# Shorter RMSNorm chains: sum of squares split between GpSimd and ScalarE, PLE mean-square issued earlier, conv LayerNorm mean moved forward

A Trainium2 kernel in raw Bass, reviewed for correctness before it was run.

## The reference

~~~python
import math
import jax, jax.numpy as jnp
from jax import lax
import numpy as np
D_MODEL = 1024
BATCH = 1
SEQ = 256
DEPTH = 2
CHUNK = 64
WINDOW = 128
N_HEADS = 16
N_KV_HEADS = 4
HEAD_DIM = 64
GQA_GROUP = N_HEADS // N_KV_HEADS
ATTN_WIDTH = N_HEADS * HEAD_DIM
KV_WIDTH = N_KV_HEADS * HEAD_DIM
CONV_CH = 1024
CONV_WIDTH = 31
SC_CH = 1024
SC_WIDTH = 3
N_BRANCH = 3
FFN_HIDDEN = int(math.ceil(8 * D_MODEL / 3 / 256)) * 256
PLE_DIM = 256
N_BUCKETS = 32
MAX_DISTANCE = 128
EPS = 1e-6
NEG_INF = -1e30
IN_SPLITS = [ATTN_WIDTH, KV_WIDTH, KV_WIDTH, 2 * CONV_CH, SC_CH, SC_CH, SC_CH, N_BRANCH * D_MODEL]
IN_COLS = sum(IN_SPLITS)
kernel_name = "hybrid_gated_swa_conformer_shortconv_trunk"
def rmsnorm(x, g):
    x32 = x.astype(jnp.float32)
    y = x32 * lax.rsqrt(jnp.mean(x32 * x32, axis=-1, keepdims=True) + EPS)
    return (y * g.astype(jnp.float32)).astype(x.dtype)
def layernorm(x, g, b):
    x32 = x.astype(jnp.float32)
    mu = jnp.mean(x32, axis=-1, keepdims=True)
    var = jnp.mean(jnp.square(x32 - mu), axis=-1, keepdims=True)
    y = (x32 - mu) * lax.rsqrt(var + EPS)
    return (y * g.astype(jnp.float32) + b.astype(jnp.float32)).astype(x.dtype)
def t5_bucket(rel):
    half = N_BUCKETS // 2
    exact = half // 2
    ret = jnp.where(rel > 0, half, 0)
    n = jnp.abs(rel)
    large = exact + (jnp.log(jnp.maximum(n, 1).astype(jnp.float32) / exact)
                     / math.log(MAX_DISTANCE / exact) * (half - exact)).astype(jnp.int32)
    large = jnp.minimum(large, half - 1)
    return ret + jnp.where(n < exact, n, large)
def band_rel_bias(table):
    i = jnp.arange(CHUNK)[:, None]
    j = jnp.arange(2 * CHUNK)[None, :]
    rel = j - CHUNK - i
    bias = table[t5_bucket(rel)]
    bias = jnp.transpose(bias, (2, 0, 1)).astype(jnp.float32)
    return bias.reshape(N_KV_HEADS, GQA_GROUP, CHUNK, 2 * CHUNK)
def window_attention(q, k, v, sinks, bias):
    b, s, _ = q.shape
    nc = s // CHUNK
    q = q.reshape(b, nc, CHUNK, N_KV_HEADS, GQA_GROUP, HEAD_DIM)
    k = k.reshape(b, nc, CHUNK, N_KV_HEADS, HEAD_DIM)
    v = v.reshape(b, nc, CHUNK, N_KV_HEADS, HEAD_DIM)
    def band(t):
        prev = jnp.pad(t, ((0, 0), (1, 0), (0, 0), (0, 0), (0, 0)))[:, :-1]
        return jnp.concatenate([prev, t], axis=2)
    kb, vb = band(k), band(v)
    logits = jnp.einsum('bnigrd,bnjgd->bngrij', q, kb).astype(jnp.float32) * (HEAD_DIM ** -0.5)
    logits = logits + bias
    valid = (jnp.arange(nc)[:, None] > 0) | (jnp.arange(2 * CHUNK)[None, :] >= CHUNK)
    logits = jnp.where(valid[None, :, None, None, None, :], logits, NEG_INF)
    sink_col = jnp.broadcast_to(
        sinks.astype(jnp.float32).reshape(N_KV_HEADS, GQA_GROUP)[None, None, :, :, None, None],
        logits.shape[:-1] + (1,))
    probs = jax.nn.softmax(jnp.concatenate([logits, sink_col], axis=-1), axis=-1)[..., :-1]
    out = jnp.einsum('bngrij,bnjgd->bnigrd', probs.astype(vb.dtype), vb)
    return out.reshape(b, s, ATTN_WIDTH)
def causal_dwconv(x, w):
    kw, c = w.shape
    return lax.conv_general_dilated(
        x, w[:, None, :].astype(x.dtype), window_strides=(1,), padding=[(kw - 1, 0)],
        dimension_numbers=('NWC', 'WIO', 'NWC'), feature_group_count=c)
def setup_inputs(seed: int = 0) -> dict:
    key = jax.random.key(seed)
    ks = jax.random.split(key, 24)
    f32 = jnp.float32
    def nrm(k, shape, scale):
        return jax.random.normal(k, shape, f32) * scale
    def gain(k, shape):
        return 1.0 + 0.05 * jax.random.normal(k, shape, f32)
    L = DEPTH
    return {
        "x": jax.random.normal(ks[0], (BATCH, SEQ, D_MODEL), f32),
        "p": jax.random.normal(ks[1], (L, BATCH, SEQ, PLE_DIM), f32),
        "rel_table": nrm(ks[2], (N_BUCKETS, N_HEADS), 0.5),
        "norm_mix": gain(ks[3], (L, D_MODEL)),
        "w_in": nrm(ks[4], (L, D_MODEL, IN_COLS), D_MODEL ** -0.5),
        "attn_sinks": nrm(ks[5], (L, N_HEADS), 0.5),
        "w_attn_out": nrm(ks[6], (L, ATTN_WIDTH, D_MODEL), ATTN_WIDTH ** -0.5),
        "conv_dw": nrm(ks[7], (L, CONV_WIDTH, CONV_CH), CONV_WIDTH ** -0.5),
        "conv_dw_bias": nrm(ks[8], (L, CONV_CH), 0.02),
        "conv_ln_gain": gain(ks[9], (L, CONV_CH)),
        "conv_ln_bias": nrm(ks[10], (L, CONV_CH), 0.02),
        "w_conv_out": nrm(ks[11], (L, CONV_CH, D_MODEL), CONV_CH ** -0.5),
        "sc_conv": nrm(ks[12], (L, SC_WIDTH, SC_CH), SC_WIDTH ** -0.5),
        "w_sc_out": nrm(ks[13], (L, SC_CH, D_MODEL), SC_CH ** -0.5),
        "w_mix_out": nrm(ks[14], (L, D_MODEL, D_MODEL), D_MODEL ** -0.5),
        "norm_ffn": gain(ks[15], (L, D_MODEL)),
        "w_ffn_gate": nrm(ks[16], (L, D_MODEL, FFN_HIDDEN), D_MODEL ** -0.5),
        "w_ffn_up": nrm(ks[17], (L, D_MODEL, FFN_HIDDEN), D_MODEL ** -0.5),
        "w_ffn_down": nrm(ks[18], (L, FFN_HIDDEN, D_MODEL), FFN_HIDDEN ** -0.5),
        "w_ple": nrm(ks[19], (L, PLE_DIM, D_MODEL), PLE_DIM ** -0.5),
        "norm_ple": gain(ks[20], (L, D_MODEL)),
        "w_ple_gate": nrm(ks[21], (L, D_MODEL, D_MODEL), D_MODEL ** -0.5),
        "norm_final": gain(ks[22], (D_MODEL,)),
    }
def reference(x, p, rel_table, norm_mix, w_in, attn_sinks, w_attn_out, conv_dw, conv_dw_bias,
              conv_ln_gain, conv_ln_bias, w_conv_out, sc_conv, w_sc_out, w_mix_out, norm_ffn,
              w_ffn_gate, w_ffn_up, w_ffn_down, w_ple, norm_ple, w_ple_gate, norm_final):
    b, s, d = x.shape
    bias = band_rel_bias(rel_table)
    offs = np.cumsum(IN_SPLITS)[:-1].tolist()
    for i in range(DEPTH):
        h = rmsnorm(x, norm_mix[i])
        proj = h @ w_in[i]
        q, k, v, cglu, sc_b, sc_c, sc_h, gates = jnp.split(proj, offs, axis=-1)
        y_a = window_attention(q, k, v, attn_sinks[i], bias) @ w_attn_out[i]
        ca, cb = jnp.split(cglu, 2, axis=-1)
        c = ca * jax.nn.sigmoid(cb)
        c = causal_dwconv(c, conv_dw[i]) + conv_dw_bias[i]
        c = jax.nn.silu(layernorm(c, conv_ln_gain[i], conv_ln_bias[i]))
        y_b = c @ w_conv_out[i]
        y_c = (sc_b * causal_dwconv(sc_c * sc_h, sc_conv[i])) @ w_sc_out[i]
        g = jax.nn.sigmoid(gates.reshape(b, s, N_BRANCH, d))
        mix = g[:, :, 0] * y_a + g[:, :, 1] * y_b + g[:, :, 2] * y_c
        x = x + mix @ w_mix_out[i]
        h2 = rmsnorm(x, norm_ffn[i])
        x = x + (jax.nn.silu(h2 @ w_ffn_gate[i]) * (h2 @ w_ffn_up[i])) @ w_ffn_down[i]
        gate = jax.nn.sigmoid(rmsnorm(x, norm_ple[i]) @ w_ple_gate[i])
        x = x + (p[i] @ w_ple[i]) * gate
    return rmsnorm(x, norm_final)
_drawn_inputs = setup_inputs
def setup_inputs(seed=0):
    import zlib
    import numpy as np
    out = dict(_drawn_inputs(seed))
    spreads = {}
    factors = {'attn_sinks': 8.0, 'conv_dw_bias': 3.298, 'conv_ln_bias': 7.046, 'norm_ple': 5.539}
    for name, (base, spread) in spreads.items():
        noise = np.random.default_rng([zlib.crc32(name.encode()), seed]).standard_normal(out[name].shape)
        drawn = base * np.exp(spread * noise) if base else spread * noise
        out[name] = __import__('jax').numpy.asarray(drawn.astype(out[name].dtype))
    for name, factor in factors.items():
        out[name] = (out[name] * factor).astype(out[name].dtype)
    return out
~~~

## The kernel before

This version passed the check below.

Parts that the change does not touch are left out, as marked.

~~~python
from contextlib import ExitStack
import numpy as np
import concourse.bass as bass
from concourse import mybir
F32 = mybir.dt.float32
F32R = mybir.dt.float32r
ACT = mybir.ActivationFunctionType
ALU = mybir.AluOpType
AX_X = mybir.AxisListType.X
P = 128
D_MODEL = 1024
SEQ = 256
DEPTH = 2
CHUNK = 64
N_HEADS = 16
N_KV_HEADS = 4
HEAD_DIM = 64
CONV_WIDTH = 31
SC_WIDTH = 3
FFN_HIDDEN = 2816
PLE_DIM = 256
N_BUCKETS = 32
MAX_DISTANCE = 128
EPS = 1e-6
NEG_INF = -1e30
DT = D_MODEL // P
FT = FFN_HIDDEN // P
PT = PLE_DIM // P
QT = N_HEADS * HEAD_DIM // P
KT = N_KV_HEADS * HEAD_DIM // P
TB = SEQ // P
CPAD = CONV_WIDTH - 1
SPAD = SC_WIDTH - 1
BPC = 16
RING = 4
RAW_RING = 2
BANKS = 4
FA = 12
FB = FT - FA
SECTIONS = [("cglu", 2 * DT, DT), ("qkv", 2 * KT + QT, DT), ("sc", 3 * DT, DT), ("attn_out", 2 * DT, DT),
# ... lines 41 to 49 left out
STRIPS, CHUNKS = _s, _b // BPC
assert CHUNKS % RING == 0 and STRIPS % BANKS == 0
USES = STRIPS // BANKS
G_MIX, G_FFN, G_PLE, CONV_B, LN_G, LN_B = (DT * i for i in range(6))
SC_W = 6 * DT
CONV_W = SC_W + SC_WIDTH * DT
NPRM = CONV_W + CONV_WIDTH * DT
REL = 2 * SEQ // 2 + CHUNK
KEYS = P + CHUNK
POOL_ROUNDS = [(2, 3), (4,)]
DVE_ROUNDS = [(0, 1), (5, 6), (7,)]
POOL_TILE, POOL_TILES = 2, 3
POOL_STEPS = POOL_TILES * (2 * CONV_WIDTH - 1)
DVE_TAPS = [(_t, _e, _k) for _round in DVE_ROUNDS for _k in range(CONV_WIDTH) for _e, _t in enumerate(_round)]
MEAN_AT, VAR_AT = 3, 5
TAPS = (6, 6, 1, 2, 6, 6)
UNITS = 5 * DT + FT + DT
def build(nc, x, p, wstream, prm, gfin, nsinks, table, onehot, ident, out):
    ctx = ExitStack()
    with ctx:
        def sb(name, shape, dt=F32):
            return ctx.enter_context(nc.sbuf_tensor(name, shape, dt))
        def sem(name):
            return ctx.enter_context(nc.semaphore(name))
        psum = [ctx.enter_context(nc.psum_tensor(f"bank{i}", [P, 512], F32)) for i in range(8)]
        w_raw = sb("w_raw", [P, RAW_RING, BPC * P])
        w_hi = sb("w_hi", [P, RING, BPC * P], F32R)
        w_lo = sb("w_lo", [P, RING, BPC * P], F32R)
# ... lines 78 to 83 left out
        sq = sb("sq", [P, 2, SEQ])
        sqsum = sb("sqsum", [P, SEQ])
        rstd = sb("rstd", [P, SEQ])
        gated = sb("gated", [P, 2, SEQ])
        prod = sb("prod", [P, 2, SEQ])
        part = hf[:, 2:4, :]
        ple_gates = [gated[:, 0, :], gated[:, 1, :], prod[:, 0, :], prod[:, 1, :]]
        cv = sb("cv", [P, DT, CPAD + SEQ])
        cacc = sb("cacc", [P, 2, SEQ])
        pacc = sb("pacc", [P, 2, SEQ])
        ptmp = sb("ptmp", [P, 2, SEQ])
        mu = sb("mu", [P, SEQ])
        z = sb("z", [P, 2, SPAD + SEQ])
        zacc = sb("zacc", [P, 2, SEQ])
        qm = sb("qm", [P, DT, SEQ])
        kk = sb("kk", [P, KT, SEQ])
        vv = part
        v_tok = sb("v_tok", [P, TB, KT * P])
        bias = sb("bias", [P, N_HEADS, KEYS])
        probs = sb("probs", [P, 2, 2, P + SEQ])
        probs_t = sb("probs_t", [P, 2, P + SEQ])
        o_tok = sb("o_tok", [P, TB, P])
        smx = sb("smx", [P, 2, TB, 2])
        snm = sb("snm", [P, 2, TB, 2])
        ssk = sb("ssk", [P, 2, TB, 2])
# ... lines 109 to 123 left out
        rel_dram = nc.dram_tensor("rel_bias_by_distance", (N_HEADS, REL), F32, kind="Internal").ap()
        rel_rows = nc.dram_tensor("rel_bias_rows", (N_HEADS, P, REL), F32, kind="Internal").ap()
# ... lines 126 to 209 left out
        def _(sp):
            for k in range(2):
                sp.dma_start(xs[:, k * DT // 2:(k + 1) * DT // 2, :], x[:, k * DT // 2:(k + 1) * DT // 2, :]).then_inc(x_in[k], 16)
            for n in range(RAW_RING):
                sp.dma_start(w_raw[:, n, :], wstream[n]).then_inc(raw_loaded[n], 16)
# ... lines 215 to 218 left out
            for k in range(4):
                sp.wait_ge(out_ready, 2 * k + 2)
                sp.dma_start(out[:, 2 * k:2 * k + 2, :], xs[:, 2 * k:2 * k + 2, :]).then_inc(out_stored, 16)
            sp.wait_ge(out_stored, 4 * 16)
        @block.tensor
        def _(pe):
            def mm3(bank, blk, hi, lo, first, last):
# ... lines 226 to 230 left out
                return nc.tensor.matmul(o, wl, hi, start=False, stop=last, skip_group_check=True)
            def strip(L, s, blk, src, ktiles, ds=0, dc=0, ready=None):
                hi, lo, t0 = src
                bank = s % BANKS
                pe.wait_ge(bank_read[bank], L * USES + ds + s // BANKS + 1)
                for k in range(ktiles):
                    if (blk + k) % BPC == 0 or k == 0:
                        pe.wait_ge(lo_ready, L * CHUNKS + dc + (blk + k) // BPC + 1)
                    if ready is not None:
                        ready(k)
                    mm = mm3(bank, blk + k, hi[:, t0 + k, :], lo[:, t0 + k, :], k == 0, k == ktiles - 1)
                mm.then_inc(strip_done, 1)
            def strip_quad(L, s, blk, ready, ds=0, dc=0):
                for k in range(DT):
                    ready(k)
                    for e in range(4):
                        if k == 0:
                            pe.wait_ge(bank_read[(s + e) % BANKS], L * USES + ds + (s + e) // BANKS + 1)
                        if k == 0 and e % 2 == 0:
                            pe.wait_ge(lo_ready, L * CHUNKS + dc + blk // BPC + e // 2 + 1)
                        mm = mm3((s + e) % BANKS, blk + e * DT + k, h_hi[:, k, :], h_lo[:, k, :], k == 0, k == DT - 1)
                        if k == DT - 1:
                            mm.then_inc(strip_done, 1)
            h_src = (h_hi, h_lo, 0)
            def h_tile(L, n):
                def ready(k):
                    pe.wait_ge(hlo_ready, (L * 3 + n) * DT + k + 1)
                return ready
            def mean_square(q):
                pe.wait_ge(sqsum_ready, q + 1)
                nc.tensor.matmul(psum[4][:, 0:SEQ], ones[:, :], sqsum[:, :], start=True, stop=False)
                pe.wait_ge(sq_ready, q + 1)
                nc.tensor.matmul(psum[4][:, 0:SEQ], ones[:, :], sq[:, 1, :],
                                 start=False, stop=True).then_inc(ms_ready, 1)
            pe.wait_ge(tab_in, 32)
            nc.tensor.matmul(psum[5][0:N_HEADS, 0:REL], tab[:, :], hot, start=True, stop=True).then_inc(rel_made, 1)
            pe.wait_ge(consts_set, 1)
            with pe.Fori(0, DEPTH) as L:
                mean_square(L * 3)
                strip_quad(L, 0, 0, h_tile(L, 0))
                for s in range(4, 2 * DT):
                    strip(L, s, DT * s, h_src, DT)
                for s in range(2 * KT + QT):
                    strip(L, S0["qkv"] + s, BPC * C0["qkv"] + DT * s, h_src, DT)
                def v_transpose():
                    for b in range(TB):
                        for t in range(KT):
                            if b == 0:
                                wait_read(pe, L, S0["qkv"] + KT + t, (S0["qkv"] + KT + t) % BANKS)
                            mm = nc.tensor.transpose(psum[6][:, b * KT * P + t * P:b * KT * P + (t + 1) * P],
                                                     vv[:, t, b * P:(b + 1) * P], idt[:, :])
                    mm.then_inc(vt_done, 1)
                def scores(t):
                    s = S0["qkv"] + 2 * KT + t
                    wait_read(pe, L, s, s % BANKS)
                    for e in range(2):
                        rows = slice(e * HEAD_DIM, (e + 1) * HEAD_DIM)
                        if t > 0:
                            pe.wait_ge(s_added, L * 2 * QT + 2 * (t - 1) + e + 1)
                        nc.tensor.matmul(psum[4 + e][:, 0:P], qm[rows, t, 0:P], kk[rows, t // 4, 0:P],
                                         start=True, stop=True)
                        nc.tensor.matmul(psum[4 + e][:, P:P + KEYS], qm[rows, t, P:SEQ], kk[rows, t // 4, CHUNK:SEQ],
                                         start=True, stop=True).then_inc(s_done, 1)
                def probs_transpose(t):
                    for e in range(2):
                        pe.wait_ge(exp_done, L * 2 * QT + 2 * t + e + 1)
                        if e == 0 and t > 0:
                            pe.wait_ge(o_ready, L * QT + t)
                        if e == 0 and t == 0:
                            pe.wait_ge(vtok_ready, L + 1)
                        if e == 1 and t > 1:
                            pe.wait_ge(attn_lo, L * QT + t - 1)
                        for c in range(3):
                            mm = nc.tensor.transpose(psum[6 + e][:, c * P:(c + 1) * P],
                                                     probs[:, t % 2, e, c * P:(c + 1) * P], idt[:, :])
                        mm.then_inc(pt_done, 1)
                def weigh_values(t):
                    g = 2 * (t // 4)
                    pe.wait_ge(pt_copied, L * 2 * QT + 2 * t + 2)
                    pe.wait_ge(vtok_ready, L + 1)
                    for e in range(2):
                        v = slice((g + e) * HEAD_DIM, (g + e + 1) * HEAD_DIM)
# ... lines 313 to 315 left out
                        mm = nc.tensor.matmul(o[1], probs_t[:, e, 2 * P:3 * P], v_tok[:, 1, v], start=False, stop=True)
                    mm.then_inc(pv_done, 1)
                def out_transpose(t):
                    pe.wait_ge(o_ready, L * QT + t + 1)
                    if t == QT - 1:
                        pe.wait_ge(attn_lo, L * QT + t)
                    for b in range(TB):
                        mm = nc.tensor.transpose(psum[7][:, b * P:(b + 1) * P], o_tok[:, b, :], idt[:, :])
                    mm.then_inc(ot_done, 1)
                if True:
                    v_transpose()
                    for j in range(C0["attn_out"] - C0["sc"]):
# ... lines 328 to 336 left out
                        strip(L, S0["sc"] + 2 * j + 1, BPC * (C0["sc"] + j) + DT, h_src, DT)
                def branch(name, i, src, ready, js=range(RING)):
                    for j in js:
                        s, blk = S0[name] + 2 * j, BPC * (C0[name] + j)
                        strip(L, s, blk, h_src, DT, ds=2 * i, dc=RING * i)
                        strip(L, s + 1, blk + DT, src, DT, ds=2 * i, dc=RING * i,
                              ready=ready if j == 0 else None)
                def tiles_ready(sm, base):
                    return lambda k: pe.wait_ge(sm, base + k + 1)
                with pe.Fori(0, 2) as i:
                    branch("attn_out", i, (act_hi, act_lo, 0), tiles_ready(attn_lo, L * QT))
                sc_src = (act_hi, act_lo, DT)
                branch("sc_out", 0, sc_src, tiles_ready(sc_lo, L * DT), js=range(MEAN_AT))
                pe.wait_ge(csum_step, L * 2 * (DT - 1) + DT - 1)
                nc.tensor.matmul(psum[4][:, 0:SEQ], ones[:, :], sqsum[:, :], start=True, stop=True).then_inc(cmean_done, 1)
                branch("sc_out", 0, sc_src, None, js=range(MEAN_AT, VAR_AT))
                pe.wait_ge(csum_step, L * 2 * (DT - 1) + 2 * (DT - 1))
                nc.tensor.matmul(psum[4][:, 0:SEQ], ones[:, :], sqsum[:, :], start=True, stop=True).then_inc(cvar_done, 1)
                branch("sc_out", 0, sc_src, None, js=range(VAR_AT, DT))
                with pe.Fori(0, 2) as i:
                    branch("conv_out", i, (act_hi, act_lo, 0), tiles_ready(conv_lo, L * DT))
                def plain(name, n, ktiles, src, ready):
                    for m in range(n):
                        strip(L, S0[name] + m, BPC * C0[name] + m * ktiles, src, ktiles, ready=ready if m == 0 else None)
# ... lines 361 to 367 left out
                for j in range(2, RING):
                    ffn_chunk("ffn_a", j)
                with pe.Fori(1, FA // RING) as i:
                    for j in range(RING):
                        ffn_chunk("ffn_a", j, ds=2 * i, dc=RING * i)
                plain("down_a", DT, FA, (act_hi, act_lo, 0), tiles_ready(ffn_lo, L * FT))
                with pe.Fori(0, FB // RING) as i:
                    for j in range(RING):
                        ffn_chunk("ffn_b", j, ds=2 * i, dc=RING * i)
                for j in range(FB // RING * RING, FB):
                    ffn_chunk("ffn_b", j)
                plain("down_b", DT, FB, (act_hi, act_lo, 0), tiles_ready(ffn_lo, L * FT + FA))
                plain("ple", DT, PT, (act_hi, act_lo, FA), lambda k: pe.wait_ge(p_lo, L + 1))
                mean_square(L * 3 + 2)
                strip_quad(L, S0["ple_gate"], BPC * C0["ple_gate"], h_tile(L, 2))
                for m in range(4, DT):
                    strip(L, S0["ple_gate"] + m, BPC * C0["ple_gate"] + DT * m, h_src, DT)
            mean_square(3 * DEPTH)
        @block.scalar
        def _(act):
            act.dma_start(tab[:, :], table).then_inc(tab_in, 16)
            act.dma_start(hot, onehot).then_inc(tab_in, 16)
            act.dma_start(prms[:, :, :], prm).then_inc(prm_in, 16)
            act.dma_start(idt[:, :], ident).then_inc(idt_in, 16)
            act.dma_start(sinks[:, :, :], nsinks).then_inc(sinks_in, 16)
            act.dma_start(gfs[:, :], gfin).then_inc(sinks_in, 16)
            def copy(o, i, **kw):
                return nc.scalar.activation(o, i, ACT.Identity, **kw)
            def round_chunk(L, n, after=None, dc=0, dn=0):
                act.wait_ge(raw_loaded[n % RAW_RING],
                            (L * (CHUNKS // RAW_RING) + dn // RAW_RING + n // RAW_RING + 1) * 16 if isinstance(dn, int)
                            else (L * (CHUNKS // RAW_RING) + dn + n // RAW_RING + 1) * 16)
                if after is not None:
                    act.wait_ge(strip_done, L * STRIPS + after)
                copy(w_hi[:, n % RING, :], w_raw[:, n % RAW_RING, :]).then_inc(hi_ready, 1)
            def square_last(q):
                nc.scalar.activation(sq[:, 1, :], xs[:, DT - 1, :], ACT.Square).then_inc(sq_ready, 1)
            def root(q):
                act.wait_ge(ms_ready, q + 1)
                nc.scalar.activation(rstd[:, :], psum[4][:, 0:SEQ], ACT.Sqrt, bias=eps[:, :]).then_inc(std_ready, 1)
            def round_h(q):
                for t in range(DT):
                    act.wait_ge(hf_ready, q * DT + t + 1)
                    copy(h_hi[:, t, :], hf[:, t % 4, :]).then_inc(hhi_ready, 1)
            for k in range(2):
                act.wait_ge(x_in[k], 16)
                half = slice(k * DT // 2, (k + 1) * DT // 2)
                nc.scalar.activation(qm[:, half, :], xs[:, half, :], ACT.Square).then_inc(sq0_ready, 1)
            act.wait_ge(prm_in, 16)
            act.wait_ge(consts_set, 2)
            act.wait_ge(rel_made, 1)
            copy(rel_bias, psum[5][0:N_HEADS, 0:REL]).then_inc(rel_copied, 1)
            round_chunk(0, 0)
            root(0)
            round_chunk(0, 1)
            round_h(0)
            for n in range(RAW_RING, RING):
                round_chunk(0, n)
            with act.Fori(0, DEPTH) as L:
                def after_chunk(c, i=0):
                    if c + RING >= CHUNKS:
                        with act.If(L < DEPTH - 1):
# ... lines 430 to 475 left out
                def round_attn(t):
                    act.wait_ge(ot_done, L * QT + t + 1)
                    copy(act_hi[:, t, :], psum[7][:, 0:SEQ]).then_inc(attn_hi, 1)
                def round_sc(t):
                    g = S0["sc"] + 3 * t + 2
                    wait_read(act, L, g, g % BANKS)
                    copy(act_hi[:, DT + t, :], prod[:, t % 2, :]).then_inc(sc_hi, 1)
                for j in range(C0["attn_out"] - C0["sc"]):
                    after_chunk(C0["sc"] + j - 1)
# ... lines 485 to 500 left out
                def dev_squares(t):
                    act.wait_ge(dev_ready, L * DT + t + 1)
                    if t >= 2:
                        act.wait_ge(csum_step, L * 2 * (DT - 1) + DT - 1 + max(1, t - 2))
                    nc.scalar.activation(sq[:, t % 2, :], cv[:, t, CPAD:], ACT.Square).then_inc(csq_ready, 1)
                def conv_silu(t):
                    act.wait_ge(cz_ready, L * DT + t + 1)
# ... lines 508 to 513 left out
                    act.wait_ge(csilu_ready, L * DT + t + 1)
                    copy(act_hi[:, t, :], hf[:, t % 2, :]).then_inc(conv_hi, 1)
                for j in range(DT):
                    branch_gates("attn_out", 2 * DT, j,
                                 S0["attn_out"] + 2 * (j - 2) + 1 if j >= 2 else S0["sc"] + 3 * (DT - 2 + j) + 1)
                for j in range(DT):
                    branch_gates("sc_out", 3 * DT, j, S0["sc_out"] + 2 * (j - 2) + 1)
                    if j == MEAN_AT - 1:
                        act.wait_ge(cmean_done, L + 1)
                        copy(mu[:, :], psum[4][:, 0:SEQ]).then_inc(mu_ready, 1)
                    if MEAN_AT <= j < VAR_AT:
                        for t in range(DT):
                            if t * (VAR_AT - MEAN_AT) // DT == j - MEAN_AT:
                                dev_squares(t)
                    if j == VAR_AT - 1:
                        act.wait_ge(cvar_done, L + 1)
                        nc.scalar.activation(rstd[:, :], psum[4][:, 0:SEQ], ACT.Sqrt, bias=eps[:, :]).then_inc(cstd_ready, 1)
                    if j >= VAR_AT:
                        for t in range(DT):
                            if t * (DT - VAR_AT) // DT == j - VAR_AT:
                                conv_silu(t)
                for j in range(DT):
                    branch_gates("conv_out", 4 * DT, j, S0["conv_out"] + 2 * (j - 2) + 1)
                    act.wait_ge(mix_ready, L * DT + j + 1)
                    copy(act_hi[:, DT + j, :], qm[:, j, :]).then_inc(mix_hi, 1)
                def last_added(name):
                    wait_read(act, L, S0[name] + DT - 1, (S0[name] + DT - 1) % BANKS)
                for c in range(-1, DT // 2 - 1):
                    after_chunk(C0["mix_out"] + c)
                last_added("mix_out")
                square_last(L * 3 + 1)
                root(L * 3 + 1)
                round_h(L * 3 + 1)
                after_chunk(C0["mix_out"] + DT // 2 - 1)
                def ffn_unit(name, f0, j, i=0, chunk=True):
                    ds = i * 2
                    s = S0[name] + 2 * j
                    activate(5 * DT + f0 + j, s, ACT.Silu, s - 3, ds=ds)
                    if chunk:
                        after_chunk(C0[name] + j - 1, i)
                    bank = (s + 1) % BANKS
                    act.wait_ge(bank_read[bank], L * USES + ds + (s + 1) // BANKS + 2)
                    act.nop(nofuse=True)
                    copy(act_hi[:, j + i * RING, :], prod[:, j % 2, :]).then_inc(ffn_hi, 1)
                for j in range(RING):
                    ffn_unit("ffn_a", 0, j, chunk=j > 0)
                with act.Fori(1, FA // RING) as i:
                    for j in range(RING):
                        ffn_unit("ffn_a", 0, j, i)
                for j in range(-1, DT * FA // BPC - 1):
                    after_chunk(C0["down_a"] + j)
                with act.Fori(0, FB // RING) as i:
                    for j in range(RING):
                        ffn_unit("ffn_b", FA, j, i)
                for j in range(FB // RING * RING, FB):
                    ffn_unit("ffn_b", FA, j)
                act.wait_ge(p_loaded, (L + 1) * 16)
                copy(act_hi[:, FA:FA + PT, :], p_in[:, :, :]).then_inc(p_hi, 1)
                for c in range(-1, DT * FB // BPC - 1):
                    after_chunk(C0["down_b"] + c)
                last_added("down_b")
                square_last(L * 3 + 2)
                for t in range(DT):
                    s = S0["ple"] + t
                    wait_strip(act, L, s)
                    copy(qm[:, t, :], psum[s % BANKS][:, 0:SEQ]).then_inc(bank_read[s % BANKS], 1)
                root(L * 3 + 2)
                round_h(L * 3 + 2)
                after_chunk(C0["down_b"] + DT * FB // BPC - 1)
                after_chunk(C0["ple"])
                for t in range(DT):
                    s = S0["ple_gate"] + t
                    wait_strip(act, L, s)
                    if t >= 4:
                        act.wait_ge(ple_prod, L * DT + t - 3)
                    nc.scalar.activation(ple_gates[t % 4], psum[s % BANKS][:, 0:SEQ], ACT.Sigmoid
                                         ).then_inc(bank_read[s % BANKS], 1)
                    if t in (3, 5):
                        after_chunk(C0["ple_gate"] + t // 2 - 1)
                act.wait_ge(ple_added, (L + 1) * DT)
                square_last(L * 3 + 3)
            root(3 * DEPTH)
        @block.vector
        def _(dve):
            for b in range(BANKS):
                nc.vector.memset(psum[b][:, 0:1], 0.0).then_inc(bank_read[b], 1)
            nc.vector.memset(ones[:, :], 1.0 / D_MODEL).then_inc(consts_set, 1)
            nc.vector.memset(eps[:, :], EPS).then_inc(consts_set, 1)
            nc.vector.memset(cv[:, :, 0:CPAD], 0.0)
            nc.vector.memset(z[:, :, 0:SPAD], 0.0)
            nc.vector.memset(probs[:, :, :, P:P + CHUNK], 0.0).then_inc(dve_set, 1)
            def low_chunk(L, n, after=None, dn=0):
                dve.wait_ge(hi_ready, L * CHUNKS + dn + n + 1)
# ... lines 607 to 612 left out
            def inverse(q):
                dve.wait_ge(std_ready, q + 1)
                nc.vector.reciprocal(rstd[:, :], rstd[:, :]).then_inc(rstd_ready, 1)
                dve.wait_ge(rstd_ready, q + 1)
            def norm(q, L, col):
                inverse(q)
                def split(t):
                    dve.wait_ge(hhi_ready, q * DT + t + 1)
                    low(h_lo[:, t, :], hf[:, t % 4, :], h_hi[:, t, :], hlo_ready)
                for t in range(DT):
                    if t >= 2:
                        split(t - 2)
                    if t >= 4:
                        dve.wait_ge(hlo_ready, q * DT + t - 3)
                    nc.vector.scalar_tensor_tensor(out=hf[:, t % 4, :], in0=xs[:, t, :], in1=rstd[:, :],
                                                   scalar=prms[:, L, col + t:col + t + 1],
                                                   op0=ALU.mult, op1=ALU.mult).then_inc(hf_ready, 1)
                split(DT - 2)
                split(DT - 1)
            for k in range(2):
                dve.wait_ge(sq0_ready, k + 1)
                nc.vector.tensor_tensor(qm[:, 4 * k:4 * k + 2, :], qm[:, 4 * k:4 * k + 2, :], qm[:, 4 * k + 2:4 * k + 4, :],
                                        ALU.add).then_inc(sq0_added, 1)
            dve.wait_ge(sq0_added, 2)
            nc.vector.tensor_tensor(sqsum[:, :], qm[:, 0, :], qm[:, 4, :], ALU.add).then_inc(sqsum_ready, 1)
            nc.vector.tensor_tensor(sq[:, 1, :], qm[:, 1, :], qm[:, 5, :], ALU.add).then_inc(sq_ready, 1)
            for n in range(2):
                low_chunk(0, n)
            dve.wait_ge(prm_in, 16)
            norm(0, 0, G_MIX)
            for n in range(2, RING):
                low_chunk(0, n)
            dve.wait_ge(sinks_in, 32)
            dve.wait_ge(dve_set, 1)
            with dve.Fori(0, DEPTH) as L:
                with dve.If(L > 0):
                    norm(L * 3, L, G_MIX)
                    for n in range(RING // 2, RING):
# ... lines 651 to 697 left out
                def softmax(t):
                    r = t % 2
                    for e in range(2):
# ... lines 701 to 705 left out
                        nc.vector.tensor_tensor(probs[:, r, e, P + CHUNK:P + SEQ], psum[4 + e][:, P:P + KEYS],
                                                bias[:, head, :], ALU.add).then_inc(s_added, 1)
                    dve.wait_ge(s_added, L * 2 * QT + 2 * t + 2)
                    if t >= 2:
# ... lines 710 to 788 left out
                for j in range(DT):
                    gate_product(part[:, j % 2, :], 3 * DT + j, S0["sc_out"] + 2 * j + 1)
                    wait_read(dve, L, S0["sc_out"] + 2 * j + 1, (S0["sc_out"] + 2 * j + 1) % BANKS)
                    nc.vector.tensor_tensor(qm[:, j, :], qm[:, j, :], part[:, j % 2, :], ALU.add).then_inc(mix_added, 1)
                    after_chunk(C0["sc_out"] + j - 1)
                    if j < MEAN_AT - 1:
                        taps(TAPS[5] if j < MEAN_AT - 2 else len(DVE_TAPS))
                    if j == MEAN_AT - 1:
                        dve.wait_ge(mu_ready, L + 1)
                        for t in range(DT):
                            nc.vector.tensor_tensor(cv[:, t, CPAD:], cv[:, t, CPAD:], mu[:, :], ALU.subtract).then_inc(dev_ready, 1)
                    if j == VAR_AT - 1:
                        dve.wait_ge(cstd_ready, L + 1)
                        nc.vector.reciprocal(rstd[:, :], rstd[:, :]).then_inc(crstd_ready, 1)
                        dve.wait_ge(crstd_ready, L + 1)
                        for t in range(DT):
                            nc.vector.tensor_tensor(cv[:, t, CPAD:], cv[:, t, CPAD:], rstd[:, :], ALU.mult).then_inc(cz_ready, 1)
                    if j >= VAR_AT:
                        for t in range(DT):
# ... lines 808 to 810 left out
                for j in range(DT):
# ... lines 812 to 814 left out
                    wait_read(dve, L, s, s % BANKS)
                    nc.vector.tensor_tensor(qm[:, j, :], qm[:, j, :], part[:, j % 2, :], ALU.add).then_inc(mix_ready, 1)
                    dve.wait_ge(mix_hi, L * DT + j + 1)
                    low(act_lo[:, DT + j, :], qm[:, j, :], act_hi[:, DT + j, :], mix_lo)
                    after_chunk(C0["conv_out"] + j - 1)
                def add_strip(name, t):
                    s = S0[name] + t
                    wait_strip(dve, L, s)
                    nc.vector.tensor_tensor(xs[:, t, :], psum[s % BANKS][:, 0:SEQ], xs[:, t, :],
                                            ALU.add).then_inc(bank_read[s % BANKS], 1)
                after_chunk(C0["mix_out"] - 1)
                for t in range(DT):
# ... lines 827 to 830 left out
                after_chunk(C0["mix_out"] + DT // 2 - 1)
                def ffn_unit(name, f0, j, i=0, chunk=True):
                    ds = i * 2
                    s = S0[name] + 2 * j
# ... lines 835 to 860 left out
                for t in range(DT):
                    add_strip("down_b", t)
                    while done < DT * FB // BPC - 1 and AFTER[C0["down_b"] + done] <= S0["down_b"] + t + 1:
                        after_chunk(C0["down_b"] + done)
                        done += 1
                norm(L * 3 + 2, L, G_PLE)
                after_chunk(C0["down_b"] + done)
                after_chunk(C0["ple"])
                for t in range(DT):
                    s = S0["ple_gate"] + t
                    wait_read(dve, L, s, s % BANKS)
                    nc.vector.tensor_tensor(qm[:, t, :], qm[:, t, :], ple_gates[t % 4], ALU.mult).then_inc(ple_prod, 1)
                    if t % 2:
                        for u in (t - 1, t):
                            dve.wait_ge(ple_prod, L * DT + u + 1)
                            nc.vector.tensor_tensor(xs[:, u, :], xs[:, u, :], qm[:, u, :], ALU.add).then_inc(ple_added, 1)
                    if t in (3, 5):
                        after_chunk(C0["ple_gate"] + t // 2 - 1)
            inverse(3 * DEPTH)
            for t in range(DT):
                nc.vector.scalar_tensor_tensor(out=xs[:, t, :], in0=xs[:, t, :], scalar=gfs[:, t:t + 1], in1=rstd[:, :],
                                               op0=ALU.mult, op1=ALU.mult).then_inc(out_ready, 1)
        @block.gpsimd
        def _(pool):
            def sum_squares(q, ready):
                base = (q - 1) * (2 * DT - 4)
                for t in range(DT - 1):
                    ready(t)
                    if t > 0:
                        pool.wait_ge(sqsum_step, base + 2 * t - 1)
                    o = sq[:, 0, :] if t else sqsum[:, :]
                    nc.gpsimd.tensor_tensor(o, xs[:, t, :], xs[:, t, :], ALU.mult).then_inc(sqsum_step, 1)
                    if t > 0:
                        pool.wait_ge(sqsum_step, base + 2 * t)
                        nc.gpsimd.tensor_tensor(sqsum[:, :], sqsum[:, :], sq[:, 0, :], ALU.add
                                                ).then_inc(sqsum_step if t < DT - 2 else sqsum_ready, 1)
            pool.wait_ge(rel_copied, 1)
            pool.dma_start(rel_dram, rel_bias).then_inc(rel_stored, 16)
            pool.wait_ge(rel_stored, 16)
            pool.dma_start(rel_rows, bass.AP(tensor=rel_dram.tensor, offset=0, ap=[[REL, N_HEADS], [0, P], [1, REL]])
                           ).then_inc(rel_stored, 16)
            pool.wait_ge(rel_stored, 32)
            skewed = bass.AP(tensor=rel_rows.tensor, offset=P - 1, ap=[[REL - 1, P], [P * REL, N_HEADS], [1, KEYS]])
            pool.dma_start(bias[:, :, :], skewed).then_inc(bias_in, 16)
            pool.wait_ge(bias_in, 16)
            nc.gpsimd.memset(bias[0:CHUNK, :, P:KEYS], NEG_INF).then_inc(bias_ready, 1)
            pool.wait_ge(bias_ready, 1)
            nc.gpsimd.memset(bias[CHUNK:P, :, 0:CHUNK], NEG_INF).then_inc(bias_ready, 1)
# ... lines 909 to 911 left out
            with pool.Fori(0, DEPTH) as L:
                pool.wait_ge(pool_prm, L + 1)
                n, summed = 0, [0, 0]
                for tiles in POOL_ROUNDS:
                    for k in range(CONV_WIDTH):
                        made = [0, 0]
                        for e, t in enumerate(tiles):
# ... lines 919 to 924 left out
                            if k == 0:
                                b = t - POOL_TILE
                                nc.gpsimd.tensor_scalar(pacc[:, e, :], cv[:, t, 0:SEQ], pool_w[:, c:c + 1],
                                                        pool_b[:, b:b + 1], ALU.mult, ALU.add).then_inc(pool_step, 1)
                            else:
                                nc.gpsimd.tensor_scalar(ptmp[:, e, :], cv[:, t, k:k + SEQ], pool_w[:, c:c + 1], 0.0,
                                                        ALU.mult, ALU.add).then_inc(pool_step, 1)
                            n += 1
                            made[e] = n
                        for e, t in enumerate(tiles if k else ()):
                            pool.wait_ge(pool_step, L * POOL_STEPS + made[e])
                            o = pacc[:, e, :] if k < CONV_WIDTH - 1 else cv[:, t, CPAD:]
                            nc.gpsimd.tensor_tensor(o, pacc[:, e, :], ptmp[:, e, :], ALU.add).then_inc(pool_step, 1)
                            n += 1
                            made[e] = n
                        summed = [max(m, g) for m, g in zip(made, summed)]
                pool.wait_ge(pool_step, L * POOL_STEPS + n)
                for t in range(1, DT):
# ... lines 943 to 947 left out
                    a = cv[:, 0, CPAD:] if t == 1 else sqsum[:, :]
                    nc.gpsimd.tensor_tensor(sqsum[:, :], a, cv[:, t, CPAD:], ALU.add).then_inc(csum_step, 1)
                for t in range(DT):
                    if t >= 1:
# ... lines 952 to 954 left out
                        a = sq[:, 0, :] if t == 1 else sqsum[:, :]
                        nc.gpsimd.tensor_tensor(sqsum[:, :], a, sq[:, t % 2, :], ALU.add).then_inc(csum_step, 1)
                s = S0["sc"] + 3 * DT - 1
                wait_read(pool, L, s, s % BANKS)
                pool.nop(nofuse=True)
                pool.dma_start(p_in[:, :, :], p[:, L, :, :]).then_inc(p_loaded, 16)
                def strip_added(name):
                    return lambda t: wait_read(pool, L, S0[name] + t, (S0[name] + t) % BANKS)
                sum_squares(L * 3 + 1, strip_added("mix_out"))
                sum_squares(L * 3 + 2, strip_added("down_b"))
                sum_squares(L * 3 + 3, lambda t: pool.wait_ge(ple_added, L * DT + t + 1))
def _bucket_one_hot():
    rel = np.arange(REL) - (P - 1) - CHUNK
# ... lines 968 to 1021 left out
def kernel(**inputs):
# ... lines 1023 to 1041 left out
    for name in arrays:
        arrays[name] = np.ascontiguousarray(arrays[name])
        args.append(nc.dram_tensor(f"in_{name}", arrays[name].shape, mybir.dt.from_np(arrays[name].dtype),
                                   kind="ExternalInput").ap())
    args.append(nc.dram_tensor("out_y", (P, DT, SEQ), F32, kind="ExternalOutput").ap())
# ... lines 1047 to 1051 left out
~~~

## The change

The change shortens the waits around each RMSNorm. GpSimd now sums the squares of six tiles, ScalarE squares the last two into `mu` and `sq[:, 1, :]`, and TensorE adds all three parts in one PSUM accumulation. The mean-square before the PLE gate is issued after three PLE strips, so that the square root and normalisation overlap the other five. The convolution mean is taken one `sc_out` unit earlier, the first Sqrt is issued early on ScalarE, and the start-up and final residual additions are split so that their consumers can start sooner.

~~~diff
--- before.py
+++ after.py
@@ -60,10 +60,11 @@
 DVE_ROUNDS = [(0, 1), (5, 6), (7,)]
 POOL_TILE, POOL_TILES = 2, 3
 POOL_STEPS = POOL_TILES * (2 * CONV_WIDTH - 1)
 DVE_TAPS = [(_t, _e, _k) for _round in DVE_ROUNDS for _k in range(CONV_WIDTH) for _e, _t in enumerate(_round)]
-MEAN_AT, VAR_AT = 3, 5
-TAPS = (6, 6, 1, 2, 6, 6)
+MEAN_AT, VAR_AT = 2, 5
+PLE_AHEAD = 3
+TAPS = (6, 6, 1, 1, 6, 6)
 UNITS = 5 * DT + FT + DT
 def build(nc, x, p, wstream, prm, gfin, nsinks, table, onehot, ident, out):
     ctx = ExitStack()
     with ctx:
@@ -92,8 +93,9 @@
         cacc = sb("cacc", [P, 2, SEQ])
         pacc = sb("pacc", [P, 2, SEQ])
         ptmp = sb("ptmp", [P, 2, SEQ])
         mu = sb("mu", [P, SEQ])
+        sq_last = [mu[:, :], sq[:, 1, :]]
         z = sb("z", [P, 2, SPAD + SEQ])
         zacc = sb("zacc", [P, 2, SEQ])
         qm = sb("qm", [P, DT, SEQ])
         kk = sb("kk", [P, KT, SEQ])
@@ -258,11 +260,12 @@
                 return ready
             def mean_square(q):
                 pe.wait_ge(sqsum_ready, q + 1)
                 nc.tensor.matmul(psum[4][:, 0:SEQ], ones[:, :], sqsum[:, :], start=True, stop=False)
-                pe.wait_ge(sq_ready, q + 1)
-                nc.tensor.matmul(psum[4][:, 0:SEQ], ones[:, :], sq[:, 1, :],
-                                 start=False, stop=True).then_inc(ms_ready, 1)
+                for e in range(2):
+                    pe.wait_ge(sq_ready, 2 * q + e + 1)
+                    mm = nc.tensor.matmul(psum[4][:, 0:SEQ], ones[:, :], sq_last[e], start=False, stop=e == 1)
+                mm.then_inc(ms_ready, 1)
             pe.wait_ge(tab_in, 32)
             nc.tensor.matmul(psum[5][0:N_HEADS, 0:REL], tab[:, :], hot, start=True, stop=True).then_inc(rel_made, 1)
             pe.wait_ge(consts_set, 1)
             with pe.Fori(0, DEPTH) as L:
@@ -376,10 +379,13 @@
                         ffn_chunk("ffn_b", j, ds=2 * i, dc=RING * i)
                 for j in range(FB // RING * RING, FB):
                     ffn_chunk("ffn_b", j)
                 plain("down_b", DT, FB, (act_hi, act_lo, 0), tiles_ready(ffn_lo, L * FT + FA))
-                plain("ple", DT, PT, (act_hi, act_lo, FA), lambda k: pe.wait_ge(p_lo, L + 1))
-                mean_square(L * 3 + 2)
+                pe.wait_ge(p_lo, L + 1)
+                for m in range(DT):
+                    if m == PLE_AHEAD:
+                        mean_square(L * 3 + 2)
+                    strip(L, S0["ple"] + m, BPC * C0["ple"] + m * PT, (act_hi, act_lo, FA), PT)
                 strip_quad(L, S0["ple_gate"], BPC * C0["ple_gate"], h_tile(L, 2))
                 for m in range(4, DT):
                     strip(L, S0["ple_gate"] + m, BPC * C0["ple_gate"] + DT * m, h_src, DT)
             mean_square(3 * DEPTH)
@@ -399,23 +405,26 @@
                             else (L * (CHUNKS // RAW_RING) + dn + n // RAW_RING + 1) * 16)
                 if after is not None:
                     act.wait_ge(strip_done, L * STRIPS + after)
                 copy(w_hi[:, n % RING, :], w_raw[:, n % RAW_RING, :]).then_inc(hi_ready, 1)
-            def square_last(q):
-                nc.scalar.activation(sq[:, 1, :], xs[:, DT - 1, :], ACT.Square).then_inc(sq_ready, 1)
+            def square_last(ready):
+                for e in range(2):
+                    ready(DT - 2 + e)
+                    nc.scalar.activation(sq_last[e], xs[:, DT - 2 + e, :], ACT.Square).then_inc(sq_ready, 1)
             def root(q):
                 act.wait_ge(ms_ready, q + 1)
                 nc.scalar.activation(rstd[:, :], psum[4][:, 0:SEQ], ACT.Sqrt, bias=eps[:, :]).then_inc(std_ready, 1)
             def round_h(q):
                 for t in range(DT):
                     act.wait_ge(hf_ready, q * DT + t + 1)
                     copy(h_hi[:, t, :], hf[:, t % 4, :]).then_inc(hhi_ready, 1)
+            act.wait_ge(consts_set, 2)
+            nc.scalar.activation(rstd[:, 0:1], eps[:, :], ACT.Sqrt)
             for k in range(2):
                 act.wait_ge(x_in[k], 16)
                 half = slice(k * DT // 2, (k + 1) * DT // 2)
                 nc.scalar.activation(qm[:, half, :], xs[:, half, :], ACT.Square).then_inc(sq0_ready, 1)
             act.wait_ge(prm_in, 16)
-            act.wait_ge(consts_set, 2)
             act.wait_ge(rel_made, 1)
             copy(rel_bias, psum[5][0:N_HEADS, 0:REL]).then_inc(rel_copied, 1)
             round_chunk(0, 0)
             root(0)
@@ -535,14 +544,13 @@
                 for j in range(DT):
                     branch_gates("conv_out", 4 * DT, j, S0["conv_out"] + 2 * (j - 2) + 1)
                     act.wait_ge(mix_ready, L * DT + j + 1)
                     copy(act_hi[:, DT + j, :], qm[:, j, :]).then_inc(mix_hi, 1)
-                def last_added(name):
-                    wait_read(act, L, S0[name] + DT - 1, (S0[name] + DT - 1) % BANKS)
+                def strip_added(name):
+                    return lambda t: wait_read(act, L, S0[name] + t, (S0[name] + t) % BANKS)
                 for c in range(-1, DT // 2 - 1):
                     after_chunk(C0["mix_out"] + c)
-                last_added("mix_out")
-                square_last(L * 3 + 1)
+                square_last(strip_added("mix_out"))
                 root(L * 3 + 1)
                 round_h(L * 3 + 1)
                 after_chunk(C0["mix_out"] + DT // 2 - 1)
                 def ffn_unit(name, f0, j, i=0, chunk=True):
@@ -570,15 +578,15 @@
                 act.wait_ge(p_loaded, (L + 1) * 16)
                 copy(act_hi[:, FA:FA + PT, :], p_in[:, :, :]).then_inc(p_hi, 1)
                 for c in range(-1, DT * FB // BPC - 1):
                     after_chunk(C0["down_b"] + c)
-                last_added("down_b")
-                square_last(L * 3 + 2)
+                square_last(strip_added("down_b"))
                 for t in range(DT):
                     s = S0["ple"] + t
                     wait_strip(act, L, s)
                     copy(qm[:, t, :], psum[s % BANKS][:, 0:SEQ]).then_inc(bank_read[s % BANKS], 1)
-                root(L * 3 + 2)
+                    if t == PLE_AHEAD - 1:
+                        root(L * 3 + 2)
                 round_h(L * 3 + 2)
                 after_chunk(C0["down_b"] + DT * FB // BPC - 1)
                 after_chunk(C0["ple"])
                 for t in range(DT):
@@ -589,10 +597,9 @@
                     nc.scalar.activation(ple_gates[t % 4], psum[s % BANKS][:, 0:SEQ], ACT.Sigmoid
                                          ).then_inc(bank_read[s % BANKS], 1)
                     if t in (3, 5):
                         after_chunk(C0["ple_gate"] + t // 2 - 1)
-                act.wait_ge(ple_added, (L + 1) * DT)
-                square_last(L * 3 + 3)
+                square_last(lambda t: act.wait_ge(ple_added, L * DT + t + 1))
             root(3 * DEPTH)
         @block.vector
         def _(dve):
             for b in range(BANKS):
@@ -628,15 +635,15 @@
                                                    scalar=prms[:, L, col + t:col + t + 1],
                                                    op0=ALU.mult, op1=ALU.mult).then_inc(hf_ready, 1)
                 split(DT - 2)
                 split(DT - 1)
-            for k in range(2):
-                dve.wait_ge(sq0_ready, k + 1)
-                nc.vector.tensor_tensor(qm[:, 4 * k:4 * k + 2, :], qm[:, 4 * k:4 * k + 2, :], qm[:, 4 * k + 2:4 * k + 4, :],
-                                        ALU.add).then_inc(sq0_added, 1)
-            dve.wait_ge(sq0_added, 2)
-            nc.vector.tensor_tensor(sqsum[:, :], qm[:, 0, :], qm[:, 4, :], ALU.add).then_inc(sqsum_ready, 1)
-            nc.vector.tensor_tensor(sq[:, 1, :], qm[:, 1, :], qm[:, 5, :], ALU.add).then_inc(sq_ready, 1)
+            dve.wait_ge(sq0_ready, 1)
+            nc.vector.tensor_tensor(qm[:, 0:2, :], qm[:, 0:2, :], qm[:, 2:4, :], ALU.add).then_inc(sq0_added, 1)
+            dve.wait_ge(sq0_added, 1)
+            nc.vector.tensor_tensor(sqsum[:, :], qm[:, 0, :], qm[:, 1, :], ALU.add).then_inc(sqsum_ready, 1)
+            dve.wait_ge(sq0_ready, 2)
+            for e in range(2):
+                nc.vector.tensor_tensor(sq_last[e], qm[:, 4 + e, :], qm[:, 6 + e, :], ALU.add).then_inc(sq_ready, 1)
             for n in range(2):
                 low_chunk(0, n)
             dve.wait_ge(prm_in, 16)
             norm(0, 0, G_MIX)
@@ -869,10 +876,10 @@
                 for t in range(DT):
                     s = S0["ple_gate"] + t
                     wait_read(dve, L, s, s % BANKS)
                     nc.vector.tensor_tensor(qm[:, t, :], qm[:, t, :], ple_gates[t % 4], ALU.mult).then_inc(ple_prod, 1)
-                    if t % 2:
-                        for u in (t - 1, t):
+                    if t % 2 or t == DT - 2:
+                        for u in (t - 1, t) if t < DT - 2 else (t,):
                             dve.wait_ge(ple_prod, L * DT + u + 1)
                             nc.vector.tensor_tensor(xs[:, u, :], xs[:, u, :], qm[:, u, :], ALU.add).then_inc(ple_added, 1)
                     if t in (3, 5):
                         after_chunk(C0["ple_gate"] + t // 2 - 1)
@@ -882,19 +889,19 @@
                                                op0=ALU.mult, op1=ALU.mult).then_inc(out_ready, 1)
         @block.gpsimd
         def _(pool):
             def sum_squares(q, ready):
-                base = (q - 1) * (2 * DT - 4)
-                for t in range(DT - 1):
+                base = (q - 1) * (2 * DT - 6)
+                for t in range(DT - 2):
                     ready(t)
                     if t > 0:
                         pool.wait_ge(sqsum_step, base + 2 * t - 1)
                     o = sq[:, 0, :] if t else sqsum[:, :]
                     nc.gpsimd.tensor_tensor(o, xs[:, t, :], xs[:, t, :], ALU.mult).then_inc(sqsum_step, 1)
                     if t > 0:
                         pool.wait_ge(sqsum_step, base + 2 * t)
                         nc.gpsimd.tensor_tensor(sqsum[:, :], sqsum[:, :], sq[:, 0, :], ALU.add
-                                                ).then_inc(sqsum_step if t < DT - 2 else sqsum_ready, 1)
+                                                ).then_inc(sqsum_step if t < DT - 3 else sqsum_ready, 1)
             pool.wait_ge(rel_copied, 1)
             pool.dma_start(rel_dram, rel_bias).then_inc(rel_stored, 16)
             pool.wait_ge(rel_stored, 16)
             pool.dma_start(rel_rows, bass.AP(tensor=rel_dram.tensor, offset=0, ap=[[REL, N_HEADS], [0, P], [1, REL]])
~~~

## The check

The check is the build for the chip, then a run in the instruction-level simulator with its race detector on. The run must end, and the outputs must be finite and agree with the reference within bounds. The ways it can end:

A. it passes
B. a data race: two accesses to the same memory (SBUF, PSUM or DRAM) that nothing orders, a PSUM bank conflict among them
C. a semaphore race: a wait that different increments can meet, or an increment or clear that is not ordered with a wait and can change what the wait sees
D. deadlock or hang: instructions wait on each other for ever, whether the build finds the cycle, the simulator stops, or the run times out
E. NaN or inf turns up in an output or on the way
F. wrong values: finite, but they differ from the reference by more than the check allows
G. a read of memory that was never written or still holds another tile's data, or an access out of bounds
H. the build refuses the kernel: no space, an operand or instruction that the hardware rules do not allow, or a check of the builder such as low-precision accumulation
I. the chip stops the program with an error

## The review, before the run

**`mu` used a second time (highest risk).** `sq_last = [mu[:, :], sq[:, 1, :]]` gives `mu` two roles.
- Conv role: ScalarE writes it after `cmean_done`, and VectorE reads it for the eight subtractions.
- The next writer is `square_last(strip_added("mix_out"))`. It waits on VectorE's read of mix_out strip 6, which follows those subtractions in VectorE order.
- For q=3L+2 and q=3L+3, TensorE's previous read of `mu` precedes `ms_ready`, and ScalarE has waited on that in `root`.
- The next layer's `copy(mu...)` waits for `cmean_done`, which follows `mean_square(3L)` on TensorE.
- At start-up VectorE writes `mu`, and TensorE reads it after `sq_ready`. Safe.

**`sq_ready` counts.** VectorE adds 2 at start-up, and ScalarE adds 2 at each of three calls per layer. The total is 2+12=14. The last `mean_square(6)` waits for 13 and 14. At layer 1, q=3 waits for 7 and 8, and exactly 8 have been given. ScalarE's first increment follows `ms_ready` of q=0, so the two producers cannot be confused.

**`sqsum_step` counts.** With t=0..5 the increments are 1, then 2 each for t=1..4, then 1 at t=5, whose add goes to `sqsum_ready`. That is 10 = 2*DT-6, which matches `base`. The waits `base+2t-1` and `base+2t` agree. Tiles 0..5 go to GpSimd and 6 and 7 to ScalarE, each once.

**Reuse of `sqsum` and `sq`.** GpSimd's first write of each round waits for a strip or `ple_added` value produced after TensorE's previous `mean_square`. `sq[:, 1, :]` after the conv squares is ordered through `csum_step` and `cvar_done`.

**PLE reordering.** TensorE runs strips 0–2, `mean_square`, then strips 3–7. ScalarE copies 0–2, runs `root`, then copies 3–7.
- For their banks, strips 0–3 need only down_b strips 4–7 read by VectorE. Strip 4 needs ScalarE's copy 0, which is already done. There is no cycle.
- The PLE chunk and the first two ple_gate chunks are prepared before VectorE enters `norm(L * 3 + 2...)`. `strip_quad` needs only those two gate chunks.
- Bank 4 is separate from strip banks 0–3. Its accumulation has one start and one stop.
- `h_hi` and `h_lo` were last read in ffn_b, before down_b.

**MEAN_AT=2.** VectorE runs all remaining taps at j=0 and waits for `mu_ready` at j=1, after `gate_product` and `after_chunk`.
- TensorE waits for `csum_step` after units 0 and 1, so the taps it depends on are not behind that wait.
- `dev_squares` splits 3, 3, 2 over j=2..4, covering t=0..7. The t=2 wait needs one GpSimd add, which needs only squares 0 and 1.
- The variance follows unit 4 on all engines.

**Residual tail.** The new condition adds u in the order 0,1 / 2,3 / 4,5 / 6 / 7, which is eight increments. ScalarE's waits for 7 and 8 (plus L*8) match tiles 6 and 7.

**Start-up.** `sqsum` holds tiles 0–3, and the two `sq_last` parts hold 4+6 and 5+7. VectorE reads `qm[:, 0:4]` while ScalarE writes `qm[:, 4:8]`; these are disjoint.

**Early Sqrt.** It reads `eps` after `consts_set` reaches 2 and writes `rstd[:, 0:1]`. The later Square's `sq0_ready`, then VectorE, TensorE and `ms_ready`, order it before `root(0)`. VectorE's memsets wait for nothing from ScalarE, so the earlier wait cannot block.

**Numerics and space.** Everything here stays fp32, with the summation order changed. No buffer is added.

**Least trusted place.** The second life of `mu`, together with the tap scheduler, whose body is not shown. `TAPS[3]` drops to 1, but the call with `len(DVE_TAPS)` at j=0 should drain the rest, as the same call did at j=1 before. An unseen alias of `mu` is the other residual risk.

Chances: A 87%, B 4%, C 2%, D 3%, E 0.5%, F 2%, G 0.5%, H 1%, I 0%.

Forecast: A

## The result

The version passed the check.

## Which parts matter

Each of these was run through the same check:

- the change without its part at lines 262 to 404 (from `pe.wait_ge(sq_ready, q + 1)`) of the kernel before: failed with a data race ("RaceCondition: Single-core race (core 0) / READ(sq) without proper synchronization with prior op WRITE(sq) which is DVE instruction #13, but this READ is only synchronized with DVE instructions through #12. / Prior Instruction I-6569 : DVE TensorTensor out=[dt.float32@sq_set+256:[[512, 128], [1, 256]]] in=[dt.float32@qm_set+1280:[[2048, 128], [1, 256]], dt.float32@qm_set+1792:[[2048, 128], [1, 256]]] op=AluOpType.add  update:S[sq_ready]++1")
- the change without its part at lines 412 to 417 (from `for k in range(2):`) of the kernel before: passed the check

## Why

**`sq_ready` and its two parts.** `sq_last` names two buffers, `mu` and `sq[:, 1, :]`, so each norm now gives `sq_ready` two increments. VectorE gives the pair for q=0, and ScalarE's `square_last` gives the pair for each later q. TensorE takes them in the same order with `pe.wait_ge(sq_ready, 2 * q + e + 1)`: 1 and 2 for q=0, 7 and 8 for q=3, 13 and 14 for q=6. The total is 2 + 2·3·2 = 14.

One run bears on this place, at q=0. With the part at lines 262 to 404 left out, TensorE again waits for `q + 1` and reads `sq[:, 1, :]`. Each VectorE instruction at start-up is issued once: nine memsets, the `qm` add (10), `sqsum` (11), `mu` (12), `sq[:, 1, :]` (13). The value 1 comes from instruction 12, while the bytes read come from 13. The detector said exactly that: "this READ is only synchronized with DVE instructions through #12".

**PLE order.** That left-out part also holds the PLE reorder and the new body of `square_last` (the old body makes one increment, squares tile 7 alone and never calls the wait passed to it). The race ended the run first. By reading, the old order would also have hung (not run).
- On TensorE, PLE strip 7 would stand before `mean_square(L * 3 + 2)`.
- On ScalarE, `root(L * 3 + 2)` stands before the copy of PLE strip 3.
- Strip 7 reuses strip 3's bank, so TensorE would wait for that copy while ScalarE waited for `ms_ready`.

In the version that passed, `if m == PLE_AHEAD:` puts the mean-square before strip 3. The strips ahead of it need no copy that stands behind `root`.

**GpSimd counts.** A round now covers six tiles. It adds 1 for t=0, 2 each for t=1..4 and 1 for t=5, which is 10. `base = (q - 1) * (2 * DT - 6)` advances by 10. Had it stayed at `2 * DT - 4`, the q=2 round would wait for 13 at t=1 with only 11 given, and GpSimd would wait on itself (not run).

**`mu` used twice.** In the conv phase ScalarE writes `mu` and VectorE subtracts it from eight tiles. The next write is `square_last(strip_added("mix_out"))`, which waits until mix_out strip 6 has been read. VectorE makes that read after the subtractions. Later writes follow TensorE's read because ScalarE has already waited for `ms_ready` in `root`. The conv copy waits for `cmean_done`, which follows the earlier `mean_square` on TensorE.

**Earlier conv mean.** With `MEAN_AT` at 2, `if j < MEAN_AT - 1:` holds only for j=0, and there the argument is `len(DVE_TAPS)`. The remaining taps are therefore requested before the `mu_ready` wait at j=1. With `MEAN_AT` at 1 that call would never be made (not run). The deviation squares split 3, 3, 2 over j=2..4 and cover all eight tiles.

**Residual tail.** `ple_added` rises in the order 0,1 / 2,3 / 4,5 / 6 / 7, eight times, so ScalarE's waits for 7 and 8 refer to tiles 6 and 7.

**Early Sqrt.** The change without the part at lines 412 to 417 passed too. Correctness does not rest on the early `ACT.Sqrt` or on the moved `consts_set` wait. Its write to `rstd[:, 0:1]` is replaced by `root(0)` on the same engine.

**What stays open.** No run isolates the second use of `mu`, the new body of `square_last`, the `sq_ready` counts after q=0, the moved mean, the GpSimd base or the PLE order. For these there is the pass of the whole and the reading above. The bodies of `taps` and `wait_read` are not printed.

## On a chip

The pass says nothing of speed, and no timing is shown; that a table-set switch costs about 2.7 µs on ScalarE rests on the Trainium skill (ScalarE: Activation LUTs), and whether the early Sqrt saves that cost here is not shown. The same page gives Sqrt a loose error budget and advises measuring it, so accuracy on a chip is also open.

## The review in hindsight

The forecast was right. The deciding step was counting `sq_ready` as two per norm: "At layer 1, q=3 waits for 7 and 8, and exactly 8 have been given." The failing run bears on this count at q=0 alone: there a wait for 1 does not cover the write of `sq[:, 1, :]`. The later counts rest on reading and on the pass of the whole.

The PLE argument stops early. "Strip 4 needs ScalarE's copy 0, which is already done. There is no cycle." is true, but strip 4 is not the tight case. Strip 7 needs copy 3, which stands behind `root` on ScalarE, so the place of `mean_square` relative to strip 7 is what prevents a cycle. The conclusion still holds, because TensorE issues `mean_square` before strip 3.

"Least trusted place" went to the second use of `mu` and the tap scheduler. No run tested either alone, so that ranking is neither confirmed nor refuted.

## What to carry to other kernels

When one producer step becomes two, recount every wait on its semaphore and check that the awaited value belongs to the write of the bytes being read. The run that kept the old `q + 1` wait raced because that value came from the write to the other buffer. A run with a part left out tells whether this check needs that part as a whole, not which of its lines: the failing run's part held three changes, and the tool message had to name the place. The early Sqrt could be removed and the check still passed.
